# A change to a kernel

A Trainium2 kernel in raw Bass. Each change is traced through the code before it is run; then its result is given, and at the end why.

## The inputs

From the reference program:

~~~python
D_MODEL = 1024
BATCH = 1
SEQ = 1024
DEPTH = 1
DEC_BATCH = 1
DEC_SEQ = 64
PAST_LEN = 1024
CHUNK = 64
WINDOW = 128
WINDOW_CHUNKS = WINDOW // CHUNK
HEAD_DIM = 64
ATTN_HEADS = 8
KV_HEADS = 2
ATTN_GROUP = ATTN_HEADS // KV_HEADS
RET_HEADS = 8
RET_HEAD_DIM = 64
ATTN_WIDTH = ATTN_HEADS * HEAD_DIM
KV_WIDTH = KV_HEADS * HEAD_DIM
RET_WIDTH = RET_HEADS * RET_HEAD_DIM
MIX_WIDTH = ATTN_WIDTH + RET_WIDTH
IN_WIDTH = ATTN_WIDTH + 2 * KV_WIDTH + 4 * RET_WIDTH
PEER_HEADS = 8
PEER_KEYS = 128
PEER_EXPERTS = PEER_KEYS * PEER_KEYS
PEER_QDIM = 256
PEER_HALF = PEER_QDIM // 2
PEER_TOPK = 16
PEER_BLOCK = 128
EPS = 1e-6
NEG_INF = -1e30
kernel_name = "hymba_swa_retention_peer_stream_step"
_drawn_inputs = setup_inputs
def setup_inputs(seed: int = 0) -> dict:
    key = jax.random.key(seed)
    ks = jax.random.split(key, 18)
    f32 = jnp.float32
    nrm = lambda k, shape, scale: jax.random.normal(k, shape, f32) * scale
    return {
        "x_prompt": nrm(ks[0], (BATCH, SEQ, D_MODEL), 1.0),
        "x_sample": nrm(ks[1], (DEC_BATCH, DEC_SEQ, D_MODEL), 1.0),
        "cache_attn_k": nrm(ks[2], (DEPTH, DEC_BATCH, WINDOW, KV_HEADS, HEAD_DIM), 1.0),
        "cache_attn_v": nrm(ks[3], (DEPTH, DEC_BATCH, WINDOW, KV_HEADS, HEAD_DIM), 1.0),
        "state_ret": nrm(ks[4], (DEPTH, DEC_BATCH, RET_HEADS, RET_HEAD_DIM, RET_HEAD_DIM), 1.0),
        "attn_norm_g": 1.0 + nrm(ks[5], (DEPTH, D_MODEL), 0.01),
        "w_in": nrm(ks[6], (DEPTH, D_MODEL, IN_WIDTH), D_MODEL ** -0.5),
        "attn_sinks": nrm(ks[7], (DEPTH, ATTN_HEADS), 0.5),
        "ret_norm_g": 1.0 + nrm(ks[8], (DEPTH, RET_WIDTH), 0.01),
        "w_out": nrm(ks[9], (DEPTH, MIX_WIDTH, D_MODEL), MIX_WIDTH ** -0.5),
        "ffn_norm_g": 1.0 + nrm(ks[10], (DEPTH, D_MODEL), 0.01),
        "peer_w_q": nrm(ks[11], (DEPTH, D_MODEL, PEER_HEADS * PEER_QDIM), D_MODEL ** -0.5),
        "peer_sub_keys": nrm(ks[12], (DEPTH, PEER_HEADS, 2, PEER_KEYS, PEER_HALF), PEER_HALF ** -0.5),
        "peer_u": nrm(ks[13], (DEPTH, PEER_EXPERTS, D_MODEL), D_MODEL ** -0.5),
        "peer_v": nrm(ks[14], (DEPTH, PEER_EXPERTS, D_MODEL), 0.5),
        "final_norm_g": 1.0 + nrm(ks[15], (D_MODEL,), 0.01),
    }
def setup_inputs(seed=0):
    import zlib
    import numpy as np
    out = dict(_drawn_inputs(seed))
    spreads = {}
    factors = {'attn_sinks': 77.236, 'ret_norm_g': 55.908, 'final_norm_g': 187.697, 'ffn_norm_g': 20.294}
    for name, (base, spread) in spreads.items():
        noise = np.random.default_rng([zlib.crc32(name.encode()), seed]).standard_normal(out[name].shape)
        drawn = base * np.exp(spread * noise) if base else spread * noise
        out[name] = __import__('jax').numpy.asarray(drawn.astype(out[name].dtype))
    for name, factor in factors.items():
        out[name] = (out[name] * factor).astype(out[name].dtype)
    return out
~~~

## The kernel

This version passes the check below. Parts that the changes do not touch are left out, as marked.

~~~python
from contextlib import ExitStack
import numpy as np
import concourse.bass as bass
from concourse import mybir
ALU = mybir.AluOpType
ACT = mybir.ActivationFunctionType
F32 = mybir.dt.float32
I32 = mybir.dt.int32
U32 = mybir.dt.uint32
AX_X = mybir.AxisListType.X
P = 128
D = 1024
KC = D // P
CHUNK = 64
WINDOW = 128
HD = 64
HEADS = 8
KVH = 2
RH = 8
AW = HEADS * HD
KVW = KVH * HD
RW = RH * HD
IN_W = AW + 2 * KVW + 4 * RW
C_KA, C_VA = AW, AW + KVW
C_QR = AW + 2 * KVW
C_KR, C_VR, C_GT = C_QR + RW, C_QR + 2 * RW, C_QR + 3 * RW
PH = 8
NKEY = 128
TOPK = 16
HC = 2 * PH
EPS = 1e-6
SLOTS = PH * TOPK
PROMPT_BLOCKS = 8
NBLK = PROMPT_BLOCKS + 1
SAMPLE = PROMPT_BLOCKS
MASKED_DIST = 1e30 * 256
WCOLS = 256
N_IN, N_OUT, N_Q = IN_W // WCOLS, D // WCOLS, 2 * PH * 128 // WCOLS
PIECES = N_IN + N_OUT + N_Q
WRING = 3
EARLY = 8
EARLY_LOADS = EARLY + 2
UXBUF = 2
UBUF = 4
VBUF = 5
WORK = 6144
RING = 14
SLOPES = [2.0 ** (-8.0 * (h + 1) / HEADS) for h in range(HEADS)]
def rows(b):
    return CHUNK if b == SAMPLE else P
def u_slots(b):
    return SLOTS // 2 if b == SAMPLE else SLOTS
def u_before(b):
    return SLOTS * b
def v_before(b):
    return P * b
def v_token(b, i):
    groups = rows(b) // 32
    return 32 * (i % groups) + i // groups
PHASES = [
    ([0], []),
    ([1, 2], [(0, None), (None, 0, 0, 64)]),
    ([3, 4], [(1, 0, 64, 128), (2, 1)]),
    ([5, 6], [(3, 2), (4, 3)]),
    ([7, 8], [(5, 4), (6, 5)]),
    ([], [(7, 6), (8, 7), (None, 8)]),
]
def place(b):
    return 2 if b == 0 else next(blocks.index(b) for blocks, _ in PHASES if b in blocks)
def sharing(b):
    return [c for c in range(b + 1) if place(c) == place(b)]
QUAD = 4
PIECE = 16
LEAD = 8
def v_quads(b):
    return rows(b) // QUAD
def quads_before(b):
    return P * b // QUAD
def pieces_before(b):
    return P * b // PIECE
def seg_items(prev, seg):
    (u, v), (first, end) = seg[:2], seg[2:] or (0, P)
    us = [("u", u, k) for k in range(u_slots(u))] if u is not None else []
    vs = [("v", v, k) for k in range(first, min(end, rows(v)))] if v is not None else []
    lead = LEAD if us else 0
    items = [("load", u, 0)] * bool(us) + us[:lead // 2]
    if vs and not first:
        items.append(("spread", v, 0))
    items += us[lead // 2:lead]
    if prev[1] is not None:
        items.append(("final", prev[1], 0))
    if not vs:
        return items + us[lead:] + [("weights", u, 0)]
    at, n = lead, len(vs) // QUAD
    for q in range(n):
        items += vs[QUAD * q:QUAD * q + QUAD]
        through = first // QUAD + q
        piece = through // (PIECE // QUAD) + 1
        if through % (PIECE // QUAD) == 1 and piece * PIECE < rows(v):
            items.append(("spread", v, piece))
        to = min(len(us), lead + -(-len(us) * (q + 1) // n))
        items += us[at:to]
        if us and at < len(us) == to:
            items.append(("weights", u, 0))
        at = max(at, to)
    return items
def plan():
    prev, out = (None, None), []
    for _, segs in PHASES:
        items = []
        for seg in segs:
            items += seg_items(prev, seg)
            u, v = seg[:2]
            prev = (u, v if v is not None and (seg[3:] or (rows(v),))[0] >= rows(v) else None)
        out.append(items)
    out[-1].append(("final", prev[1], 0))
    return out
PLAN = plan()
def gather_order():
    order = {}
    for items in PLAN:
        for kind, b, k in items:
            if kind == "u":
                order["u", u_before(b) + k] = len(order)
            elif kind == "v":
                order["v", v_before(b) + k] = len(order)
    return order
class Pace:
    NORM, PIECE, ATTN, PEER, BEGUN_PEER = 6, 3.6, 55, 105, 58
    SPARE = 6
    def __init__(self, blocks, items):
        g = len(blocks)
        begun = blocks == PHASES[1][0]
        self.slots = len(items)
        at, self.base = 0.0, {}
        for name, width in (("norm1", 0 if begun else g * self.NORM),
                            ("w_in", g * (N_IN - EARLY * begun) * self.PIECE), ("attn", g * self.ATTN),
                            ("w_out", g * N_OUT * self.PIECE), ("norm2", g * self.NORM),
                            ("w_q", g * N_Q * self.PIECE),
                            ("peer", g * (self.BEGUN_PEER if begun else self.PEER))):
            self.base[name] = at
            at += width
        self.total = at
        self.floors = []
        for n, (kind, u, _) in enumerate(items):
            if kind == "load" and u + UXBUF in blocks:
                self.floors.append((self.base["norm2"] + self.NORM * blocks.index(u + UXBUF), n + 1))
        self.done = {"w_in": g * EARLY} if begun else {}
        self.width = {"norm1": self.NORM, "norm2": self.NORM, "attn": self.ATTN,
                      "peer": self.BEGUN_PEER if begun else self.PEER,
                      "w_in": self.PIECE, "w_out": self.PIECE, "w_q": self.PIECE}
    def slot(self, step, n, part=0.0):
        at = self.base[step] + self.width[step] * (n - self.done.get(step, 0) + part)
        n = int(at / self.total * (self.slots - self.SPARE)) if self.slots else 0
        return max([n] + [end for start, end in self.floors if at >= start])
def shape_constants():
# ... lines 157 to 172 left out
        half = slice(HD * (h % 2), HD * (h % 2) + HD)
# ... lines 174 to 178 left out
    iota = np.tile(np.arange(TOPK), (P, 1))
# ... lines 180 to 182 left out
CONST_WIDTHS = [WINDOW + P, RH * P, RH // 2 * P, 2 * RH, RH, TOPK, P]
def hymba_peer_program(nc, x_prompt, x_sample, cache_attn_k, cache_attn_v, state_ret, attn_norm_g, w_in,
# ... lines 185 to 189 left out
    def w_piece(n):
        if n < N_IN:
            view, n = w_views[0], n
        elif n < N_IN + N_OUT:
            view, n = w_views[1], n - N_IN
        else:
            view, n = w_views[2], n - N_IN - N_OUT
        return view[:, :, n * WCOLS:(n + 1) * WCOLS]
    def x_rows(b):
        return x_sample[0] if b == SAMPLE else x_prompt[0, b * P:(b + 1) * P, :]
    def y_rows(b):
        return y_sample[0] if b == SAMPLE else y_prompt[0, b * P:(b + 1) * P, :]
    x1_dram = nc.dram_tensor("x1_scratch", (NBLK, P, D), F32).ap()
    with ExitStack() as ctx:
        def sb(name, shape, dt=F32):
            return ctx.enter_context(nc.sbuf_tensor(name, shape, dt))
        def sem(name):
            return ctx.enter_context(nc.semaphore(name))
# ... lines 208 to 223 left out
        x_in = sb("x_in", [P, 2, D])
        h_nat = sb("h_nat", [P, D])
        u_x = sb("u_x", [P, UXBUF, D])
        actT = sb("actT", [P, 2, KC, P])
        wide = sb("wide", [P, 2 * IN_W])
        early = ring[:, 2:5, :].rearrange("p r n -> p (r n)")
        x_of = {0: ring[:, 0, :]}
        act_of = {0: ring[:, 1, :].rearrange("p (k t) -> p k t", t=P)}
        proj_of, pq_of = {0: early[:, 0:IN_W]}, {0: early[:, 0:HC * P]}
        for blocks, _ in PHASES[1:]:
            for g, b in enumerate(blocks):
                x_of[b], act_of[b] = x_in[:, g, :], actT[:, g]
                proj_of[b] = wide[:, g * IN_W:(g + 1) * IN_W]
                pq_of[b] = wide[:, g * HC * P:(g + 1) * HC * P]
        work = sb("work", [P, WORK])
        off = [0]
        def part(n):
            off[0] += n
            assert off[0] <= WORK
            return work[:, off[0] - n:off[0]]
        KW = WINDOW + P
        scores = part(HEADS * KW).rearrange("p (h k) -> p h k", h=HEADS)
# ... lines 246 to 281 left out
        stats = sb("stats", [P, 8, HEADS])
        row_max, neg_max, sink_e, den, rden, r_sum, r_var, r_std = (stats[:, i, :] for i in range(8))
        norm_s = sb("norm_s", [P, 8])
        g_stat = sb("g_stat", [P, 2, PH])
        u_idx = sb("u_idx", [P, UBUF, SLOTS], I32)
        v_idx = sb("v_idx", [P, VBUF, P], I32)
        u_gate = sb("u_gate", [P, UBUF, SLOTS])
        hidden = sb("hidden", [P, SLOTS])
        weight = sb("weight", [P, SLOTS])
        weightT = sb("weightT", [P, P])
        spread = sb("spread", [P, 2 * PIECE * 32 + 31])
        x1_v = sb("x1_v", [P, D])
        fin_s = sb("fin_s", [P, 4])
        ps = ctx.enter_context(nc.psum_tensor("ps", [P, 8, 512], F32))
        B_UX, B_ACC = 4, 6
        ux_ps = ps[:, B_UX:B_UX + 2, :].rearrange("p a n -> p (a n)")
        consts_in = sem("consts_in")
        cache_in = sem("cache_in")
        keys_in = sem("keys_in")
# ... lines 301 to 340 left out
        ux_ready = sem("ux_ready")
        gelu_ready, weight_ready, weight_tr, weightT_ready, spread_ready = (
            sem("gelu_ready"), sem("weight_ready"), sem("weight_tr"), sem("weightT_ready"), sem("spread_ready"))
        acc_read, fin_ms, fin_sd, y_ready = sem("acc_read"), sem("fin_ms"), sem("fin_sd"), sem("y_ready")
        block = ctx.enter_context(nc.Block())
        class Threader:
            def __init__(self, item):
                self.item = item
            def phase(self, n):
                blocks, _ = PHASES[n]
                self.pace, self.todo, self.at = Pace(blocks, PLAN[n]), PLAN[n], 0
            def upto(self, n):
                while self.at < min(n, len(self.todo)):
                    self.item(*self.todo[self.at])
                    self.at += 1
            def step(self, name, n, part=0.0):
                self.upto(self.pace.slot(name, n, part))
            def rest(self):
                self.upto(len(self.todo))
        class Chain:
            def __init__(self, eng, own):
                self.eng, self.own, self.count, self.last = eng, own, {}, None
            def put(self, ins, signal=None):
                signal = signal or self.own
                ins.then_inc(signal, 1)
                self.count[signal.name] = self.count.get(signal.name, 0) + 1
                self.last = (signal, self.count[signal.name])
            def settle(self):
                self.eng.wait_ge(*self.last)
        following = PHASES[1][0]
        early_h = {3: 0, 6: 1}
        order = gather_order()
        gathers = {n: kind for kind, n in order.items()}
        def await_tile(eng, kind, n):
            at = order[kind, n]
            eng.wait_ge(landed[at % RING], 16 * (at // RING + 1))
            return ring[:, at % RING, :]
        def nothing(*_):
            pass
        @block.sync
        def _(sp):
            def load_piece(blocks, n):
                b0, G = blocks[0], len(blocks)
                m = n - WRING
                if m < 0 and b0:
                    sp.wait_ge(q_done, N_Q * b0)
                elif 0 <= m < N_IN:
                    sp.wait_ge(in_done, N_IN * b0 + (m + 1) * G)
                elif N_IN <= m < N_IN + N_OUT:
                    sp.wait_ge(out_done, N_OUT * b0 + (m - N_IN + 1) * G)
                elif m >= 0:
                    sp.wait_ge(q_done, N_Q * b0 + (m - N_IN - N_OUT + 1) * G)
                sp.dma_start(wbuf[:, n % WRING], w_piece(n)).then_inc(w_landed[n % WRING], 16)
            def stream(blocks, ns):
                b0, G = blocks[0], len(blocks)
                for n in ns:
# ... lines 397 to 407 left out
                    if m == N_IN + N_OUT:
                        for g, b in enumerate(blocks):
                            th.step("norm2", g)
                            T = rows(b)
                            sp.wait_ge(x1_ready, N_OUT * b0 + (N_OUT - 1) * G + g + 1)
                            sp.dma_start(x1_dram[b, 0:T, :], x_of[b][0:T, :]).then_inc(x1_stored[place(b)], 16)
                    th.step(name, (m - first) * G + G - 1, 0.5)
                    load_piece(blocks, n)
            def load_x(b):
                g, users = place(b), sharing(b)
                if len(users) > 1:
                    sp.wait_ge(h2_ready, users[-2] + 1)
                    sp.wait_ge(x1_stored[g], 16 * (len(users) - 1))
                sp.dma_start(x_of[b][0:rows(b), :], x_rows(b)).then_inc(x_landed[g], 16)
            def store_window_and_state(b):
                T = rows(b)
# ... lines 424 to 429 left out
                        sp.wait_ge(cache_in, 64)
                        sp.dma_start(dst[0:WINDOW - T, :], old[T:WINDOW, :]).then_inc(side_stored, 16)
                sp.wait_ge(state_ready, b + 1)
                dst = (new_s_sample if b == SAMPLE else new_s_prompt)[0, 0].rearrange("(a e) d f -> e d a f", e=2)
                for e in range(2):
                    half = slice(HD * e, HD * e + HD)
                    src = state[half, :, half] if b == SAMPLE else state_p[half, :, :]
                    sp.dma_start(dst[e], src).then_inc(side_stored, 16)
            th = Threader(nothing)
            for n_phase, (blocks, _) in enumerate(PHASES):
                th.phase(n_phase)
                th.upto(1)
                G = len(blocks)
                if not G:
                    th.rest()
                    continue
                b0 = blocks[0]
                if b0 == 0:
                    load_x(0)
                    sp.dma_start(const[:], tables).then_inc(consts_in, 16)
                    for t, src in ((g_attn, attn_norm_g[0]), (g_ffn, ffn_norm_g[0]), (g_ret, ret_norm_g[0]),
                                   (sinks, attn_sinks[0]), (g_fin, final_norm_g)):
                        sp.dma_start(t[:], src.partition_broadcast(P)).then_inc(consts_in, 16)
                    sp.dma_start(sims[:, :, :], peer_sub_keys[0].rearrange("h c n d -> n (h c) d")
                                 ).then_inc(keys_in, 16)
# ... lines 455 to 457 left out
                    for e in range(2):
                        half = slice(HD * e, HD * e + HD)
                        sp.dma_start(state_s[half, :, :], old[e]).then_inc(cache_in, 16)
                if b0 == 0:
                    stream(blocks, range(N_IN))
# ... lines 463 to 465 left out
                    stream(following, range(EARLY_LOADS))
                elif blocks == PHASES[1][0]:
                    stream(blocks, range(EARLY_LOADS, PIECES))
                else:
# ... lines 470 to 484 left out
            for b in (0, PROMPT_BLOCKS - 1, SAMPLE):
                sp.wait_ge(x1_stored[place(b)], 16 * len(sharing(b)))
        @block.gpsimd
        def _(pool):
            pool.memset(spread[:], 0.0).then_inc(cleared, 1)
            pool.memset(weight[:], 0.0).then_inc(cleared, 1)
            pool.memset(state[:, :, :], 0.0).then_inc(cleared, 1)
            def gather(at, table, idx):
                if at >= RING:
                    kind, n = gathers[at - RING]
                    if kind == "u":
                        pool.wait_ge(dots_done, n + 1)
                    else:
                        pool.wait_ge(summed, n // QUAD + 1)
                pool.indirect_dma_start(ring[:, at % RING, :], None, table,
                                        bass.IndirectOffsetOnAxis(ap=idx, axis=0)).then_inc(landed[at % RING], 16)
            def item(kind, b, k):
                if kind == "u":
                    i, n = b % UBUF, u_before(b) + k
                    if b == 0 and k == 0:
                        pool.wait_ge(first_experts, 1)
                        pool.wait_ge(x1_stored[place(0)], 16)
                    if k == (SLOTS // 2 if b == 0 else 0):
                        pool.wait_ge(expert_ready, 2 * b + 1)
                        if b == SAMPLE:
                            pool.wait_ge(sample_packed, 48)
                    gather(order["u", n], u_table, u_idx[:, i, k:k + 1])
                elif kind == "v":
                    i, n, t = b % VBUF, v_before(b) + k, v_token(b, k)
                    if k == 0:
                        pool.wait_ge(expertT_ready, b + 1)
                    gather(order["v", n], v_table, v_idx[:, i, t:t + 1])
            th = Threader(item)
            for n_phase, (blocks, _) in enumerate(PHASES):
                th.phase(n_phase)
                th.rest()
        @block.scalar
        def _(act):
            ch = Chain(act, act_step)
            copy = nc.scalar.copy
            def item(kind, b, k):
                if kind == "v" and k == 0:
                    act.wait_ge(x1_stored[place(b)], 16 * len(sharing(b)))
                    if b:
                        act.wait_ge(y_stored, 16 * b)
                    act.dma_start(x1_v[0:rows(b), :], x1_dram[b, 0:rows(b), :]).then_inc(x1_in, 16)
                elif kind == "weights":
                    n = u_slots(b)
                    act.wait_ge(dots_done, u_before(b) + n)
                    ch.put(nc.scalar.activation(hidden[:, 0:n], hidden[:, 0:n], ACT.Gelu), gelu_ready)
                    act.wait_ge(weight_tr, b + 1)
                    if b:
                        act.wait_ge(spread_ready, pieces_before(b))
                    ch.put(copy(weightT[:], ps[:, B_UX, 0:P]), weightT_ready)
                elif kind == "spread":
                    spread_out(b, k)
                elif kind == "load":
                    act.wait_ge(h2_ready, b + 1)
                    if b == SAMPLE:
                        act.wait_ge(sample_packed, 48)
                    if b:
                        ch.settle()
                    ch.put(copy(ux_ps, u_x[:, b % UXBUF, :]), ux_ready)
                elif kind == "final":
                    final(b)
            def spread_out(v, piece):
                n, groups = pieces_before(v) + piece, rows(v) // 32
                runs = PIECE // groups
                act.wait_ge(weightT_ready, v + 1)
                if n >= 2:
                    act.wait_ge(summed, (n - 1) * PIECE // QUAD)
                else:
                    act.wait_ge(cleared, 3)
                at = n % 2 * PIECE * 32
                dst = spread[:, at:at + PIECE * 32].rearrange("p (r j c) -> p r j c", j=groups, c=32)[:, :, :, 31]
                if v != SAMPLE:
                    src = weightT[:].rearrange("p (j r) -> p r j", j=groups)[:, piece * runs:(piece + 1) * runs, :]
                    ch.put(copy(dst, src), spread_ready)
                else:
                    for half in (slice(0, 64), slice(64, 128)):
                        src = weightT[half, half].rearrange("p (j r) -> p r j", j=groups)
                        src = src[:, piece * runs:(piece + 1) * runs, :]
                        w = copy(dst[half], src)
                    ch.put(w, spread_ready)
            def final(v):
                T = rows(v)
                act.wait_ge(fin_ms, v + 1)
                ch.put(nc.scalar.activation(fin_s[0:T, 2:3], fin_s[0:T, 1:2], ACT.Sqrt), fin_sd)
                act.wait_ge(y_ready, v + 1)
                act.dma_start(y_rows(v), x1_v[0:T, :]).then_inc(y_stored, 16)
            def square_sum(b, g, ms, sd, sq):
                T = rows(b)
                if ch.last:
                    ch.settle()
                ch.put(nc.scalar.activation(junk[0:T, :], x_of[b][0:T, :], ACT.Square,
                                            accum_out=norm_s[0:T, g:g + 1]), sq)
                act.wait_ge(ms, b + 1)
                ch.put(nc.scalar.activation(norm_s[0:T, 4 + g:5 + g], norm_s[0:T, 2 + g:3 + g], ACT.Sqrt), sd)
            def four(bank, T):
                return ps[:, bank, :].rearrange("p (c t) -> p c t", c=4)[:, :, 0:T]
            def squares_1(blocks):
                for g, b in enumerate(blocks):
                    th.step("norm1", g)
                    act.wait_ge(x_landed[place(b)], 16 * len(sharing(b)))
                    if b == 0:
                        act.wait_ge(cleared, 3)
                    square_sum(b, g, ms1_ready, sd1_ready, sq1_ready)
            def h_copied(g, b):
                T = rows(b)
                th.step("norm1", g, 0.5)
                for i in range(2):
                    act.wait_ge(h_tr, 2 * b + i + 1)
                    ch.put(copy(act_of[b][:, 4 * i:4 * i + 4, 0:T], four(i, T)), hT_ready)
            def projected(blocks, pieces):
                G = len(blocks)
                for p in pieces:
                    for g, b in enumerate(blocks):
                        m = p * G + g
                        th.step("w_in", m, 0.5)
                        act.wait_ge(in_done, N_IN * blocks[0] + m + 1)
                        T = rows(b)
                        dst, src = proj_of[b][0:T, p * WCOLS:(p + 1) * WCOLS], ps[0:T, 2 + m % 2, 0:WCOLS]
                        if p < KVH:
                            dst = proj_of[b][0:T, 0:AW].rearrange("p (j v d) -> p j v d", v=KVH, d=HD)[:, :, p, :]
                            src = src.rearrange("p (j d) -> p j d", d=HD)
                        ch.put(copy(dst, src), proj_ready)
            th = Threader(item)
            for n_phase, (blocks, _) in enumerate(PHASES):
                th.phase(n_phase)
                G = len(blocks)
                if not G:
                    th.rest()
                    continue
                b0 = blocks[0]
                begun = blocks == following
                if not begun:
                    squares_1(blocks)
                if b0 == 0:
                    for i in range(4):
                        act.wait_ge(keys_tr, i + 1)
                        ch.put(copy(keysT[:, 4 * i:4 * i + 4, :], four(i, P)), keys_ready)
                    act.wait_ge(cache_tr, 1)
                    ch.put(copy(cache_kT[:], ps[:, 0, 0:P]), keys_ready)
                if not begun:
                    for g, b in enumerate(blocks):
                        h_copied(g, b)
                projected(blocks, range(EARLY if begun else 0, N_IN))
                for g, b in enumerate(blocks):
                    T = rows(b)
# ... lines 634 to 638 left out
                    if b:
                        ch.settle()
                    ch.put(copy(kT_win[:, WINDOW:WINDOW + T], ps[:, 1, 0:T]), qk_ready)
                    act.wait_ge(qk_tr, 4 * b + 3)
                    ch.put(copy(qrT[:, :, 0:T], four(2, T)), qk_ready)
                    act.wait_ge(qk_tr, 4 * b + 4)
                    ch.put(copy(krT[:, :, 0:T], four(3, T)), qk_ready)
                    ch.put(nc.scalar.activation(gate_e[0:T, :], proj_of[b][0:T, C_GT:C_GT + RW], ACT.Exp, scale=-1.0),
                           gate_exp)
# ... lines 648 to 685 left out
                for g, b in enumerate(blocks):
                    T = rows(b)
# ... lines 688 to 704 left out
                for g, b in enumerate(blocks):
                    T = rows(b)
# ... lines 707 to 724 left out
        def _(dve):
            ch = Chain(dve, vec_step)
            v_ = nc.vector
            def item(kind, b, k):
                if kind == "u":
                    dot(b, k)
                elif kind == "weights":
                    weights(b)
                elif kind == "final":
                    final(b)
            def dot(u, k):
                n = u_before(u) + k
                if k == 0:
                    dve.wait_ge(ux_ready, u + 1)
                    if u:
                        dve.wait_ge(weight_ready, u)
                row = await_tile(dve, "u", n)
                ch.put(v_.tensor_tensor_reduce(out=row, in0=row, in1=ux_ps, scale=1.0, scalar=0.0,
                                               op0=ALU.mult, op1=ALU.add, accum_out=hidden[:, k:k + 1]), dots_done)
            def weights(u):
                i = u % UBUF
                dve.wait_ge(expert_ready, 2 * u + 2)
# ... lines 747 to 759 left out
            def final(v):
                T = rows(v)
                dve.wait_ge(summed, quads_before(v) + v_quads(v))
                dve.wait_ge(x1_in, 16 * (v + 1))
                acc = ps[0:T, B_ACC:B_ACC + 2, :].rearrange("p a n -> p (a n)")
# ... lines 765 to 776 left out
            def norm(b, g, sq, ms, sd, gain, out, out_sem):
                T = rows(b)
# ... lines 779 to 784 left out
                def last():
                    ch.put(v_.scalar_tensor_tensor(out=out[0:T, :], in0=x_of[b][0:T, :],
                                                   scalar=norm_s[0:T, 6 + g:7 + g], in1=gain[0:T, :],
                                                   op0=ALU.mult, op1=ALU.mult), out_sem)
                return last
            def norm_1(blocks):
                for g, b in enumerate(blocks):
                    th.step("norm1", g)
                    last = norm(b, g, sq1_ready, ms1_ready, sd1_ready, g_attn, h_nat, h_ready)
                    if b:
                        dve.wait_ge(h_tr, 2 * b)
                        dve.wait_ge(mix_tr, 2 * blocks[0])
                    last()
            def per_head(ap, T, n):
                return ap[0:T, :].unsqueeze(2).broadcast_to([T, HEADS, n])
            def top16(values, best, where, T, count, tick):
                for half in range(2):
                    out = slice(8 * half, 8 * half + 8)
                    ch.settle()
                    for c in range(count):
                        ch.put(v_.max(best[0:T, c, out], values[0:T, c, :]))
                        tick()
                    ch.settle()
                    for c in range(count):
                        ch.put(v_.max_index(where[0:T, c, out], best[0:T, c, out], values[0:T, c, :]))
                        tick()
                    if half == 0:
                        ch.settle()
                        for c in range(count):
                            ch.put(v_.match_replace(values[0:T, c, :], best[0:T, c, out], values[0:T, c, :], -3.0e38))
                            tick()
            th = Threader(item)
            dve.wait_ge(consts_in, 16 * 6)
            for n_phase, (blocks, _) in enumerate(PHASES):
                th.phase(n_phase)
                G = len(blocks)
                if not G:
                    th.rest()
                    continue
                b0 = blocks[0]
                if blocks != following:
                    norm_1(blocks)
                for g, b in enumerate(blocks):
                    T = rows(b)
# ... lines 829 to 837 left out
                    for h in range(HEADS):
# ... lines 839 to 841 left out
                        ch.put(v_.scalar_tensor_tensor(out=scores[0:T, h, lo:hi], in0=dist[0:T, lo:hi],
                                                       scalar=-SLOPES[h], in1=ps[0:T, h // 2, c + lo:c + hi],
                                                       op0=ALU.mult, op1=ALU.add), scores_read if h % 2 else None)
                    ch.settle()
                    ch.put(v_.tensor_reduce(row_max[0:T, :], scores[0:T, :, lo:hi], AX_X, ALU.max))
                    ch.settle()
                    ch.put(v_.tensor_tensor(row_max[0:T, :], row_max[0:T, :], sinks[0:T, :], ALU.max))
                    ch.settle()
                    ch.put(v_.tensor_tensor(sink_e[0:T, :], sinks[0:T, :], row_max[0:T, :], ALU.subtract))
                    ch.put(v_.tensor_scalar(neg_max[0:T, :], row_max[0:T, :], -1.0, None, ALU.mult), max_ready)
                    th.step("attn", g, 0.35)
                    for e in range(2):
# ... lines 854 to 921 left out
                for p in range(N_OUT):
                    for g, b in enumerate(blocks):
                        m = p * G + g
                        th.step("w_out", m, 0.5)
                        T = rows(b)
# ... lines 927 to 938 left out
                for g, b in enumerate(blocks):
                    T = rows(b)
                    th.step("peer", g, 0.1)
                    ticks = [0]
                    def tick():
                        ticks[0] += 1
                        if ticks[0] % 4 == 0:
                            th.step("peer", g, 0.1 + 0.6 * ticks[0] / (5 * (HC + PH)))
                    dve.wait_ge(sims_ready, 4 * b + 4)
                    if b >= UBUF:
                        dve.wait_ge(dots_done, u_before(b - UBUF) + u_slots(b - UBUF))
                        dve.wait_ge(weight_ready, b - UBUF + 1)
                    if b:
# ... lines 952 to 1006 left out
                    if b >= VBUF:
                        dve.wait_ge(summed, quads_before(b - VBUF) + v_quads(b - VBUF))
                    ch.put(v_.tensor_copy(v_idx[:, b % VBUF, 0:T], ps[:, 0, 0:T]), expertT_ready)
                th.rest()
        @block.tensor
        def _(pe):
            def item(kind, b, k):
                if kind == "v" and k % QUAD == QUAD - 1:
                    quad(b, k // QUAD)
                elif kind == "weights":
                    pe.wait_ge(weight_ready, b + 1)
                    pe.transpose(ps[:, B_UX, 0:P], weight[:], ident).then_inc(weight_tr, 1)
            def quad(v, q):
                if q == 0 and v:
                    pe.wait_ge(acc_read, v)
                if q % (PIECE // QUAD) == 0:
                    pe.wait_ge(spread_ready, pieces_before(v) + q // (PIECE // QUAD) + 1)
                tokens = [v_token(v, QUAD * q + i) for i in range(QUAD)]
                tiles = [await_tile(pe, "v", v_before(v) + QUAD * q + i) for i in range(QUAD)]
                for c in range(2):
                    for i, (t, tile) in enumerate(zip(tokens, tiles)):
                        j = 32 * (t // 32)
                        at = 32 * ((QUAD * q + i) % (2 * PIECE)) + 31 - t % 32
                        mm = pe.matmul(ps[j:j + 32, B_ACC + c, :], spread[:, at:at + 32],
                                       tile[:, 512 * c:512 * c + 512], start=(t % 32 == 0),
                                       stop=(t % 32 == 31), skip_group_check=True)
                mm.then_inc(summed, 1)
            def transposed(bank, T, src, count, signal, width=P):
                for c in range(count):
                    mm = pe.transpose(ps[0:width, bank, c * P:c * P + T], src(c), ident[0:T, 0:T])
                mm.then_inc(signal, 1)
            def h_transposed(g, b, free, count):
                T = rows(b)
                th.step("norm1", g, 0.5)
                pe.wait_ge(h_ready, b + 1)
                if b:
                    pe.wait_ge(hT_ready, 2 * b)
                    pe.wait_ge(free, count)
                for i in range(2):
                    transposed(i, T, lambda c: h_nat[0:T, (4 * i + c) * P:(4 * i + c + 1) * P], 4, h_tr)
            def project(blocks, grp, pieces):
                G = len(blocks)
                for p in pieces:
                    for g, b in enumerate(blocks):
                        m = p * G + g
                        th.step("w_in", m)
                        pe.wait_ge(hT_ready, 2 * b + 2)
                        if m >= 2:
                            pe.wait_ge(proj_ready, N_IN * blocks[0] + m - 1)
                        product(grp, "w_in", 0, p, m, b, in_done)
            def product(grp, name, first, p, m, b, signal):
                n, T = first + p, rows(b)
                pe.wait_ge(w_landed[n % WRING], 16 * (grp * len(range(n % WRING, PIECES, WRING)) + n // WRING + 1))
                for k in range(KC):
                    if k == KC // 2:
                        th.step(name, m, 0.5)
                    mm = pe.matmul(ps[0:T, 2 + m % 2, 0:WCOLS], act_of[b][:, k, 0:T], wbuf[:, n % WRING, k, :],
                                   start=(k == 0), stop=(k == KC - 1))
                mm.then_inc(signal, 1)
            th = Threader(item)
            pe.wait_ge(consts_in, 16 * 6)
            grp = 0
            for n_phase, (blocks, _) in enumerate(PHASES):
                th.phase(n_phase)
                G = len(blocks)
                if not G:
                    th.rest()
                    continue
                b0 = blocks[0]
                if b0 == 0:
                    pe.wait_ge(keys_in, 16)
                    for i in range(4):
# ... lines 1079 to 1082 left out
                    pe.wait_ge(keys_ready, 5)
                begun = blocks == following
                if b0:
                    pe.wait_ge(expertT_ready, b0)
                if not begun:
                    for g, b in enumerate(blocks):
                        h_transposed(g, b, sims_ready, 4 * b0)
                project(blocks, grp, range(EARLY if begun else 0, N_IN))
                for g, b in enumerate(blocks):
                    T = rows(b)
# ... lines 1093 to 1181 left out
                for g, b in enumerate(blocks):
                    T = rows(b)
# ... lines 1184 to 1202 left out
                for g, b in enumerate(blocks):
                    T = rows(b)
# ... lines 1205 to 1228 left out
_INS = ["x_prompt", "x_sample", "cache_attn_k", "cache_attn_v", "state_ret", "attn_norm_g", "w_in", "attn_sinks",
        "ret_norm_g", "w_out", "ffn_norm_g", "peer_w_q", "peer_sub_keys", "peer_u", "peer_v", "final_norm_g"]
_OUTS = [(1, 1024, D), (1, CHUNK, D), (1, 1, WINDOW, KVH, HD), (1, 1, WINDOW, KVH, HD), (1, 1, RH, HD, HD),
         (1, 1, WINDOW, KVH, HD), (1, 1, WINDOW, KVH, HD), (1, 1, RH, HD, HD)]
def kernel(**inputs):
# ... lines 1234 to 1238 left out
    for name, a in feeds:
        arrays[f"in_{name}_dram"] = a
        args.append(nc.dram_tensor(f"in_{name}_dram", a.shape, mybir.dt.from_np(a.dtype), kind="ExternalInput").ap())
    for i, shape in enumerate(_OUTS):
        args.append(nc.dram_tensor(f"out_{i}_dram", shape, F32, kind="ExternalOutput").ap())
# ... lines 1244 to 1247 left out
~~~

## The check

Each version is built for the chip and then run in the instruction-level simulator with its race detector on. The run must end, and the outputs must be finite and agree with the reference within bounds. A version can fail by a data race, a semaphore race, a deadlock, NaN or inf, wrong values, a read of memory that it has not written, or a refusal by the build. The simulator fills memory that was never written with NaN and refuses most reads of bytes that still belong to an earlier tile.

## Change 1, to the kernel above

~~~diff
--- before.py
+++ after.py
@@ -58,15 +58,15 @@
     groups = rows(b) // 32
     return 32 * (i % groups) + i // groups
 PHASES = [
-    ([0], []),
-    ([1, 2], [(0, None), (None, 0, 0, 64)]),
-    ([3, 4], [(1, 0, 64, 128), (2, 1)]),
-    ([5, 6], [(3, 2), (4, 3)]),
-    ([7, 8], [(5, 4), (6, 5)]),
-    ([], [(7, 6), (8, 7), (None, 8)]),
+    ([0], [], []),
+    ([1, 2], [0], [(0, 0, 64)]),
+    ([3, 4], [1, 2], [(0, 64, 128), (1, 0, 128)]),
+    ([5, 6], [3, 4], [(2, 0, 128), (3, 0, 128)]),
+    ([7, 8], [5, 6], [(4, 0, 128), (5, 0, 128)]),
+    ([], [7, 8], [(6, 0, 128), (7, 0, 128), (8, 0, 64)]),
 ]
 def place(b):
-    return 2 if b == 0 else next(blocks.index(b) for blocks, _ in PHASES if b in blocks)
+    return 2 if b == 0 else next(blocks.index(b) for blocks, _, _ in PHASES if b in blocks)
 def sharing(b):
     return [c for c in range(b + 1) if place(c) == place(b)]
 QUAD = 4
@@ -78,42 +78,60 @@
     return P * b // QUAD
 def pieces_before(b):
     return P * b // PIECE
-def seg_items(prev, seg):
-    (u, v), (first, end) = seg[:2], seg[2:] or (0, P)
-    us = [("u", u, k) for k in range(u_slots(u))] if u is not None else []
-    vs = [("v", v, k) for k in range(first, min(end, rows(v)))] if v is not None else []
-    lead = LEAD if us else 0
-    items = [("load", u, 0)] * bool(us) + us[:lead // 2]
-    if vs and not first:
-        items.append(("spread", v, 0))
-    items += us[lead // 2:lead]
-    if prev[1] is not None:
-        items.append(("final", prev[1], 0))
-    if not vs:
-        return items + us[lead:] + [("weights", u, 0)]
-    at, n = lead, len(vs) // QUAD
-    for q in range(n):
-        items += vs[QUAD * q:QUAD * q + QUAD]
-        through = first // QUAD + q
-        piece = through // (PIECE // QUAD) + 1
-        if through % (PIECE // QUAD) == 1 and piece * PIECE < rows(v):
-            items.append(("spread", v, piece))
-        to = min(len(us), lead + -(-len(us) * (q + 1) // n))
-        items += us[at:to]
-        if us and at < len(us) == to:
-            items.append(("weights", u, 0))
-        at = max(at, to)
-    return items
+class Planner:
+    def __init__(self):
+        self.items, self.count, self.known, self.ended = [], 0, {}, None
+    def gather(self, kind, b, k):
+        self.items.append((kind, b, k))
+        self.count += 1
+        if self.ended and self.count >= self.ended[1] + LEAD:
+            self.end()
+    def end(self):
+        if self.ended:
+            self.items.append(("final", self.ended[0], 0))
+            self.ended = None
+    def u_row(self, b, k):
+        if k == 0:
+            self.items.append(("load", b, 0))
+        self.gather("u", b, k)
+        if k == u_slots(b) - 1:
+            self.items.append(("weights", b, 0))
+            self.known[b] = self.count
+    def ready(self, b, q):
+        return q > 0 or (b in self.known and self.count >= self.known[b] + LEAD)
+    def quad(self, b, q):
+        if q == 0:
+            self.items.append(("spread", b, 0))
+            self.end()
+        for k in range(QUAD * q, QUAD * q + QUAD):
+            self.gather("v", b, k)
+        piece = q // (PIECE // QUAD) + 1
+        if q % (PIECE // QUAD) == 1 and piece * PIECE < rows(b):
+            self.items.append(("spread", b, piece))
+        if q == v_quads(b) - 1:
+            self.ended = (b, self.count)
+    def phase(self, us, vs, split, share):
+        self.items = []
+        u_left = [(b, k) for b in us for k in range(u_slots(b))]
+        v_left = [(b, q) for b, first, end in vs for q in range(first // QUAD, end // QUAD)]
+        n_u, n = len(u_left), len(u_left) + QUAD * len(v_left)
+        begun = self.count
+        while u_left or v_left:
+            x = (self.count - begun + 1) / n
+            due = n_u * (share * x / split if x < split else share + (1 - share) * (x - split) / (1 - split))
+            if u_left and (n_u - len(u_left) < due or not v_left or not self.ready(*v_left[0])):
+                for b, k in u_left[:QUAD]:
+                    self.u_row(b, k)
+                del u_left[:QUAD]
+            else:
+                self.quad(*v_left.pop(0))
+        return self.items
 def plan():
-    prev, out = (None, None), []
-    for _, segs in PHASES:
-        items = []
-        for seg in segs:
-            items += seg_items(prev, seg)
-            u, v = seg[:2]
-            prev = (u, v if v is not None and (seg[3:] or (rows(v),))[0] >= rows(v) else None)
-        out.append(items)
-    out[-1].append(("final", prev[1], 0))
+    planner, out = Planner(), []
+    for blocks, us, vs in PHASES:
+        split, share = (0.59, 0.7) if blocks and len(us) > 1 else (0.5, 0.5)
+        out.append(planner.phase(us, vs, split, share))
+    planner.end()
     return out
 PLAN = plan()
 def gather_order():
@@ -230,7 +248,7 @@
         x_of = {0: ring[:, 0, :]}
         act_of = {0: ring[:, 1, :].rearrange("p (k t) -> p k t", t=P)}
         proj_of, pq_of = {0: early[:, 0:IN_W]}, {0: early[:, 0:HC * P]}
-        for blocks, _ in PHASES[1:]:
+        for blocks, _, _ in PHASES[1:]:
             for g, b in enumerate(blocks):
                 x_of[b], act_of[b] = x_in[:, g, :], actT[:, g]
                 proj_of[b] = wide[:, g * IN_W:(g + 1) * IN_W]
@@ -347,7 +365,7 @@
             def __init__(self, item):
                 self.item = item
             def phase(self, n):
-                blocks, _ = PHASES[n]
+                blocks, _, _ = PHASES[n]
                 self.pace, self.todo, self.at = Pace(blocks, PLAN[n]), PLAN[n], 0
             def upto(self, n):
                 while self.at < min(n, len(self.todo)):
@@ -436,7 +454,7 @@
                     src = state[half, :, half] if b == SAMPLE else state_p[half, :, :]
                     sp.dma_start(dst[e], src).then_inc(side_stored, 16)
             th = Threader(nothing)
-            for n_phase, (blocks, _) in enumerate(PHASES):
+            for n_phase, (blocks, _, _) in enumerate(PHASES):
                 th.phase(n_phase)
                 th.upto(1)
                 G = len(blocks)
@@ -515,7 +533,7 @@
                         pool.wait_ge(expertT_ready, b + 1)
                     gather(order["v", n], v_table, v_idx[:, i, t:t + 1])
             th = Threader(item)
-            for n_phase, (blocks, _) in enumerate(PHASES):
+            for n_phase, (blocks, _, _) in enumerate(PHASES):
                 th.phase(n_phase)
                 th.rest()
         @block.scalar
@@ -609,7 +627,7 @@
                             src = src.rearrange("p (j d) -> p j d", d=HD)
                         ch.put(copy(dst, src), proj_ready)
             th = Threader(item)
-            for n_phase, (blocks, _) in enumerate(PHASES):
+            for n_phase, (blocks, _, _) in enumerate(PHASES):
                 th.phase(n_phase)
                 G = len(blocks)
                 if not G:
@@ -815,7 +833,7 @@
                             tick()
             th = Threader(item)
             dve.wait_ge(consts_in, 16 * 6)
-            for n_phase, (blocks, _) in enumerate(PHASES):
+            for n_phase, (blocks, _, _) in enumerate(PHASES):
                 th.phase(n_phase)
                 G = len(blocks)
                 if not G:
@@ -1066,7 +1084,7 @@
             th = Threader(item)
             pe.wait_ge(consts_in, 16 * 6)
             grp = 0
-            for n_phase, (blocks, _) in enumerate(PHASES):
+            for n_phase, (blocks, _, _) in enumerate(PHASES):
                 th.phase(n_phase)
                 G = len(blocks)
                 if not G:
~~~

### Trace

**Step 1. The diff by hunk.**
- `PHASES` becomes triples (blocks, u blocks, v ranges). Each phase keeps the same u and v rows as before.
- `place`, the `x_of` loop, `Threader.phase` and the five engine loops unpack three fields.
- `seg_items` and the old `plan` go, and `Planner` produces `PLAN`. This reorders "load", "u", "weights", "spread", "v" and "final" inside a phase. Touched through it: `order` and the ring slots, banks 4-5 (`ux_ps`, weight transpose), banks 6-7 (`B_ACC`), `weightT`, `spread`, `x1_v`, `hidden`, and the semaphores `spread_ready`, `weightT_ready`, `summed`, `y_stored`, `x1_in`, `acc_read`.
- The engines' `item` functions and their waits are unchanged.

**Step 2. Unpacking.** Every printed use of `PHASES` with a pattern now has three names. `PHASES[1][0]` is still [1, 2]. `Pace` receives blocks and `PLAN[n]`, not the triple. This closes.

**Step 3. Row sets per phase.** Phase 2 has u1, u2, v0 rows 64-127 and v1. Phase 3 has u3, u4, v2, v3. Phase 5 has u7, u8, v6, v7, v8. Does index reuse survive? Block 5 in phase 3 waits for v0 through `summed` (`b >= VBUF`), and v0 ends in phase 2. Block 6 waits for v1, also phase 2. For `UBUF` = 4, block 5 needs u1, from phase 2. This closes.

**Step 4. Finals around a new v block.** ACT's ("v", b, 0) waits `y_stored >= 16*b`, and ACT itself issues that store in `final(b-1)`. Can the final come later than the v row? `quad` with q == 0 appends "spread", then calls `self.end()`, then gathers. So final(b-1) always precedes v row 0. PE's `acc_read` wait is met by DVE's final, which is also earlier in DVE's list. The last `planner.end()` appends to the same list that `out[-1]` holds. This closes.

**Step 5. "spread" before "final".** `spread_out(v, 0)` has n = 8v and waits `summed >= (8v-1)*4`, that is quads 0..27 of block v-1 and all before. PE has these earlier in its list. The half being written last served piece n-2, which that wait covers. This closes on `act.wait_ge(summed, (n - 1) * PIECE // QUAD)`.

**Step 6. "load" after "weights".** `u_row` appends "weights" after the last row of b and "load" at row 0 of b+1. ACT's weights waits `weight_tr`, copies out of bank 4, and load does `ch.settle()` first. DVE's dots of b ended at the `dots_done` wait. Banks 4-5 are ordered.

**Step 7. `weightT` has one buffer.** ACT's weights item:
`if b: act.wait_ge(spread_ready, pieces_before(b))`, which is 8b. Each spread item adds one to `spread_ready`, and only ACT issues spread items. Thus all eight spreads of block b-1 have to stand before ("weights", b) in the list. The old plan guaranteed this: in segment (3, 2) spread piece 7 came at quad 25 and weights only with the last quad. Does `Planner` keep it? `ready` checks only that weights(b) precedes quad 0 of b; nothing ties u progress to the spreads of b-1. The loop has to be counted.

**Step 8. Phase 1.** us = [0], 128 rows. `ready(0, 0)` is false until `known[0]`, so all u rows come first, then weights(0). u_left is then empty, so quads 0..15 follow. Spread pieces 0..4 are issued (q = 0, 1, 5, 9, 13). weights(0) has no `spread_ready` wait. This closes.

**Step 9. Phase 2.** n_u = 256, 48 quads, n = 448. Below the split, due = 256·0.7·x/0.59 = 0.678(c+1), with c the phase count. The last u chunk of block 1 starts with U = 124 once c+1 > 182.9, so at c = 184 with V = 60: 15 quads, q = 16..30 of block 0. Piece 7 was appended at q = 25. weights(1) waits for 8 and 8 have been issued. weights(2): U = 252 needs x > 0.979, c = 440, V = 188, 47 quads, so block 1 is through q = 30 and its piece 7 has been issued. Total 16, wait 16. This holds.

**Step 10. Phase 3.** us = [3, 4], vs = v2 and v3: n_u = 256, 64 quads, n = 512, split 0.59, share 0.7. due = 179.2·x/0.59 = 0.5932(c+1). All chunks are of four.
- Start: c = 0, U = 0 < 0.59, a u chunk. c = 4: due 2.97 is below U = 4, so quad 0 of block 2 if ready; a delay there would only put more u rows first.
- c = 204: due 121.6 > U = 120, a u chunk; U = 124, V = 84.
- c = 208: due 0.59322·209 = 123.98, not above 124, so quad 21; V = 88. 21 % 4 = 1 gives spread piece 6.
- c = 212: due 126.4 > 124, a u chunk. It holds row 127 of block 3, and `u_row` appends ("weights", 3, 0).

At that place block 2 has quads 0..21 only. Piece 7 is appended at quad 25, which is later. Early unreadiness of block 2 does not add quads, as the same due bound governs the catch-up.

**Step 11. ACT at weights(3).** It waits `spread_ready >= pieces_before(3)` = 128·3/16 = 24. Issued: 8 (block 0), 8 (block 1), pieces 0..6 of block 2 = 7, total 23. The 24th increment comes from ACT's own ("spread", 2, 7), later in the same program. ACT stops for ever. PE's quad 28 of block 2 waits for `spread_ready` 24 as well, and DVE's first dot of block 4 waits for `ux_ready` of a load ACT never issues.

**Step 12. Can another order rescue it?** `Threader.upto` runs items strictly in list order on every engine, and `Pace` only shifts where they fall among the other work. The missing increment cannot move ahead.

**Step 13. Weighing.** Up to phase 3 the printed waits order the rearranged items, and no race or bad value was found there. The wait for 24 with 23 attainable depends on no timing. The forecast is a hang in phase 3 at ACT's weights item of block 3.

Verdict before the run: it deadlocks (chance of passing: 3 in 100).

### Result

The version deadlocked.

~~~text
DeadlockException: Deadlock detected!
simulate(): machine quiescent with 6 timeline(s) still parked — deadlock:
  Core 0: ACT waits for an instruction of its own.
  Core 0: ACT is stuck at I-9897 (TensorCopy, kernel.py:556): spread_ready (Sem193) is 23 and must be >= 24. ACT I-9929 (TensorCopy, kernel.py:580) would add 1, but comes 19 instructions after this wait, on the same engine; 44 more instructions would add to it.
  Core 0: SP is stuck at I-258 (DMACopy, kernel.py:411): out_done (Sem166) is 27 and must be >= 28. PE I-18814 (Matmult, kernel.py:1081) would add 1, but comes 18 instructions after I-18794, where PE is stuck; 8 more instructions would add to it.
  Core 0: PL is stuck at I-3837 (RegisterMove, just before kernel.py:517): dots_done (Sem186) is 512 and must be >= 513. DVE I-22763 (ISA, kernel.py:760) would add 1, but comes 2 instructions after I-12989, where DVE is stuck; 575 more instructions would add to it.
  Core 0: DVE is stuck at I-12989 (EventSemaphore, just before kernel.py:760): ux_ready (Sem188) is 4 and must be >= 5. ACT I-9900 (TensorCopy, kernel.py:565) would add 1, but comes 2 instructions after I-9897, where ACT is stuck; 4 more instructions would add to it.
  Core 0: PE is stuck at I-18794 (EventSemaphore, just before kernel.py:1081): x1_ready (Sem167) is 25 and must be >= 26. DVE I-12992 (TensorTensor, kernel.py:947) would add 1, but comes 3 instructions after I-12989, where DVE is stuck; 10 more instructions would add to it.
~~~

## Trying a fix

Steps 7, 10 and 11 found this fault: `spread_ready` is 23 against 24 because `("weights", 3, 0)` precedes `("spread", 2, 7)`. `Planner` must withhold each block's last u chunk until `pieces_before(b)` spreads are planned; dropping ACT's wait would expose the single `weightT`.

~~~diff
--- before.py
+++ after.py
@@ -82,4 +82,5 @@
     def __init__(self):
         self.items, self.count, self.known, self.ended = [], 0, {}, None
+        self.spreads = 0
     def gather(self, kind, b, k):
         self.items.append((kind, b, k))
@@ -98,9 +99,14 @@
             self.items.append(("weights", b, 0))
             self.known[b] = self.count
+    def spread(self, b, piece):
+        self.items.append(("spread", b, piece))
+        self.spreads += 1
+    def held(self, b, k):
+        return k + QUAD >= u_slots(b) and self.spreads < pieces_before(b)
     def ready(self, b, q):
         return q > 0 or (b in self.known and self.count >= self.known[b] + LEAD)
     def quad(self, b, q):
         if q == 0:
-            self.items.append(("spread", b, 0))
+            self.spread(b, 0)
             self.end()
         for k in range(QUAD * q, QUAD * q + QUAD):
@@ -108,5 +114,5 @@
         piece = q // (PIECE // QUAD) + 1
         if q % (PIECE // QUAD) == 1 and piece * PIECE < rows(b):
-            self.items.append(("spread", b, piece))
+            self.spread(b, piece)
         if q == v_quads(b) - 1:
             self.ended = (b, self.count)
@@ -120,5 +126,6 @@
             x = (self.count - begun + 1) / n
             due = n_u * (share * x / split if x < split else share + (1 - share) * (x - split) / (1 - split))
-            if u_left and (n_u - len(u_left) < due or not v_left or not self.ready(*v_left[0])):
+            if u_left and not self.held(*u_left[0]) and (
+                    n_u - len(u_left) < due or not v_left or not self.ready(*v_left[0])):
                 for b, k in u_left[:QUAD]:
                     self.u_row(b, k)
~~~

Block 3's last chunk now waits until quad 25 of block 2 has planned piece 7, so 24 increments precede its wait; block 5 meets the same guard. The needed v rows lie in the same phase and are ready, so the planner cannot run out. `load` 4 moves from about gather 216 to 232, which the floors of `Pace` follow. The main risk is a second fault in left-out waits or later items, hidden by the first hang. Chance of passing: 85 in 100.

The patched version passed the check.

The run confirms that holding back the last u chunk lets every engine finish with correct outputs; the patched version was not run on a chip. The patch cures the circular wait and keeps ACT's guard on `weightT`. It gives up some of the new pacing: quads 22 to 25 of block 2 now come before block 3's last chunk, and block 5's chunk is held likewise. A second `weightT` slot was another place to mend.

## Why change 1 failed

The deciding rule comes from the code and the message: an engine cannot pass a wait when an increment that the wait needs stands only later in its own program. Before the change `seg_items` protected the wait: for block 3 it put spread piece 7 of block 2 at quad 25 and the weights item at quad 29. `Planner.ready` orders only weights(b) before quad 0 of b. A chip would hang as well (not run).

The trace in hindsight. Steps 10 and 11 decided it. Their order and counts recompute, and the result bears them out.

Step 7 is false in "weights only with the last quad": with `to` = 8 + 4(q+1), block 3's u rows run out at quad 29 of 0..31. Piece 7 at quad 25 still comes first, so its conclusion stands.

The result settles that block 3 is the first failing weights item, so the waits of 8 and 16 in step 9 were met. The patched version's pass shows that no second fault lay behind the hang within what the check tests.

To carry over. When a planner reorders items that one engine executes in list order, check for each wait in an item that the increments it needs from that same engine stand earlier in the new list, counting at the tightest block. A single-buffered operand such as `weightT` ties the writer of b to all reads of b-1.
